# A change to a kernel

A Trainium2 kernel in raw Bass for eight cores. Each change is traced through the code before it is run; then its result is given, and at the end why.

## The inputs

From the reference program:

~~~python
D_MODEL = 1024
BATCH = 1
SEQ = 512
DEPTH = 1
HEAD_DIM = 128
GDN_HEADS = 4
GDN_QK = GDN_HEADS * HEAD_DIM
GDN_V = GDN_HEADS * HEAD_DIM
GDN_CONV = 4
GDN_CHUNK = 64
NSA_HEADS = 4
NSA_KV_GROUPS = 1
NSA_HPG = NSA_HEADS // NSA_KV_GROUPS
NSA_Q = NSA_HEADS * HEAD_DIM
NSA_KV = NSA_KV_GROUPS * HEAD_DIM
CMP_LEN = 32
CMP_STRIDE = 16
SLC_BLOCK = 64
SLC_TOPK = 16
WINDOW = 512
NSA_Q_BLOCK = 64
FORCE_SCORE = 1.0e4
MEM_LEN = 256
XA_HEADS = 4
XA_HEAD_DIM = D_MODEL // XA_HEADS
D_FF = ((8 * D_MODEL // 3 + 255) // 256) * 256
ROPE_THETA = 10000.0
LN_EPS = 1e-5
RMS_EPS = 1e-6
NEG = -1.0e30
ATTN_SCALE = HEAD_DIM ** -0.5
DN_ALPHA = (2 * DEPTH) ** 0.25
DN_BETA = (8 * DEPTH) ** -0.25
IN_SPLITS = (3 * GDN_QK, GDN_V, GDN_HEADS, GDN_HEADS, NSA_Q, 6 * NSA_KV, 3 * NSA_HEADS, D_MODEL, D_MODEL)
N_IN = sum(IN_SPLITS)
kernel_name = "hybrid_gdn_nsa_deepnorm_block"
~~~

The reference program's inputs, by name, type and shape, before any split over the cores:

~~~text
x: float32 [1, 512, 1024]
mem: float32 [1, 256, 1024]
positions: int32 [1, 512]
w_in: float32 [1, 1024, 5396]
gdn_conv_w: float32 [1, 4, 1536]
gdn_a_log: float32 [1, 4]
gdn_dt_bias: float32 [1, 4]
gdn_norm_w: float32 [1, 128]
cmp_pos_k: float32 [1, 32, 128]
cmp_pos_v: float32 [1, 32, 128]
cmp_k_w1: float32 [1, 4096, 128]
cmp_k_w2: float32 [1, 128, 128]
cmp_v_w1: float32 [1, 4096, 128]
cmp_v_w2: float32 [1, 128, 128]
w_up_gdn: float32 [1, 512, 1024]
w_up_nsa: float32 [1, 512, 1024]
w_mix_out: float32 [1, 1024, 1024]
ln1_g: float32 [1, 1024]
ln1_b: float32 [1, 1024]
xa_wq: float32 [1, 1024, 1024]
xa_wk: float32 [1, 1024, 1024]
xa_wv: float32 [1, 1024, 1024]
xa_wo: float32 [1, 1024, 1024]
ln2_g: float32 [1, 1024]
ln2_b: float32 [1, 1024]
ffn_w_gate: float32 [1, 1024, 2816]
ffn_w_up: float32 [1, 1024, 2816]
ffn_w_down: float32 [1, 2816, 1024]
ln3_g: float32 [1, 1024]
ln3_b: float32 [1, 1024]
~~~

## The kernel

This version passes the check below. Parts that the changes do not touch are left out, as marked.

~~~python
from contextlib import ExitStack
import numpy as np
import concourse.bass as bass
from concourse import mybir
F32 = mybir.dt.float32
F32R = mybir.dt.float32r
I32 = mybir.dt.int32
ALU = mybir.AluOpType
ACT = mybir.ActivationFunctionType
AX_X = mybir.AxisListType.X
NCORES = 8
P = 128
S, D, ML = 512, 1024, 256
T = S // NCORES
OWN = S - T
KD = D // P
R = S // P
H = 4
HD = 128
XH = 4
XD = D // XH
# ... lines 22 to 34 left out
COL_QG, COL_K, COL_V, COL_Z = 0, H * HD, 2 * H * HD, 3 * H * HD
COL_A = 4 * H * HD
COL_QN = COL_A + 2 * H
COL_KV6 = COL_QN + H * HD
COL_GN = COL_KV6 + 6 * HD
COL_GA = COL_GN + 3 * H
COL_GB = COL_GA + D
C_IDENT, C_UPPER, C_ONES, C_PAIR, C_LEVEL = 0, P, 2 * P, 3 * P, 4 * P
C_MASK = C_LEVEL + 2 * P
C_CMPADD, C_CMPVALID = C_MASK + S, C_MASK + S + 32
C_SEL = C_CMPVALID + 32
C_ALPHA = C_SEL + 64
C_INVF, C_SGN, C_EPSQ, C_EPSRMS, C_EPSLN = (C_ALPHA + P + n for n in range(5))
C_GROUPS = C_ALPHA + P + 5
C_VEC, C_DTB, C_ALOG = C_GROUPS + 20, C_GROUPS + 20 + 113, C_GROUPS + 20 + 117
C_HALF = C_ALOG + 4
C_NORMS = C_HALF + 4
C_ROWS = C_NORMS + 2 * P
# ... lines 53 to 59 stand in the diff
ROUND = 12582912.0
PI_SAFE = 3.1415925
# ... lines 62 to 69 stand in the diff
N_RING_STREAM = PLACE["ff", 0]
NRING = 6
FRESH = {("cmp", 1): 6, ("upb", 0): 7, ("mix", 0): 8, ("xq", 1): 9, ("xq", 2): 10, ("xq", 3): 11, ("xk", 0): 12, ("xk", 1): 13,
         ("xk", 2): 14, ("xk", 3): 15, ("xv", 0): 16, ("xv", 1): 17, ("xv", 2): 18, ("xv", 3): 19, ("ff", 11): 20}
HELD = {("ff", 12): ("upa", 0)}
NSLOT = NRING + len(FRESH)
def slots_in_order():
    slot, before, oldest = [], [], 0
    for n, load in enumerate(STREAM):
        if n < NRING or load in FRESH:
            slot.append(n if n < NRING else FRESH[load])
            before.append(None)
        elif load in HELD:
            slot.append(slot[PLACE[HELD[load]]])
            before.append(None)
        else:
            if STREAM[oldest] in HELD.values():
                oldest += 1
# ... lines 88 to 103 left out
def build(nc, xT, x_own, pos, w_abg, stream, ffn_main, ffn_rest, ffn_down, w2, memT, table, out):
    ctx = ExitStack()
    with ctx:
# ... lines 107 to 110 left out
        def reg(name, shape, at_kb, dt=F32):
            n = 4 * int(np.prod(shape[1:]))
            assert base + int(at_kb * KB) + n <= nc.sbuf_usable_end, (name, at_kb)
            return nc.alloc_sbuf_tensor_at(name, shape, dt, offset=base + int(at_kb * KB))
# ... lines 115 to 127 left out
        BT = AT + 48
        kvT = reg("kvT", [P, 2 * H, S], BT)
        nsaT = reg("nsaT", [P, 6, S], BT + 16)
        GT = BT + 28
# ... lines 132 to 136 left out
        XT = GT + 40
        Xinv = reg("Xinv", [P, H, S], XT)
        Yinv = reg("Yinv", [P, H, S], XT + 8)
        diag = reg("diag", [P, 512], XT + 16)
        diag_t = reg("diag_t", [P, 512], XT + 18)
        blkA = reg("blkA", [P, BLK * (BLK + 1)], GT)
        blkX = reg("blkX", [P, BLK * (BLK + 1)], GT + 2)
        blkZ = reg("blkZ", [P, 64], XT + 26)
        Yodd = reg("Yodd", [P, H, 2, P], XT + 16)
        Zodd = reg("Zodd", [P, H, 2, 2, T], XT + 20)
        A2Todd = reg("A2Todd", [P, 2, H, R, T], AT)
        Xodd = reg("Xodd", [P, H, R, T], AT + 16)
        Zlast = reg("Zlast", [P, H, R, T], XT + 20)
        wTneg = reg("wTneg", [P, H, S], XT + 16)
        state = reg("state", [P, H, HD], XT)
        vnew = reg("vnew", [P, H, HD], XT + 2)
        state_dec = reg("state_dec", [P, H, HD], XT + 4)
        xraw = reg("xraw", [P, KD, S], XT)
        rope_t = [reg(f"rope_t{n}", [P, S], XT + 16 + 2 * n) for n in range(4)]
        pads = reg("pads", [P, 4, S + 16], XT)
        squared = reg("squared", [P, R, P], XT + 8.5)
        sums = reg("sums", [P, R, P], GT + 8)
# ... lines 159 to 165 stand in the diff
        abgT = reg("abgT", [P, S], GT + 20)
        blk = reg("blk", [P, 2, CMP_LEN, 32], XT + 8)
        pn = reg("pn", [P, 4, S], AT + 8)
        pT = reg("pT", [P, 2, R, 2 * P], AT + 16)
        vn = reg("vn", [P, 2, S], AT + 24)
        gA = reg("gA", [P, 512], AT + 28)
        gB = reg("gB", [P, 512], AT + 30)
        xown = reg("xown", [P, 512], XT + 6)
        qraw = reg("qraw", [P, 512], XT + 16)
        znraw = reg("znraw", [P, 512], XT + 18)
        qrT = ktail[:, :, (R - 1) * P:(R - 1) * P + T + GDN_CONV - 1]
        znT = kdec[:, :, 0:P]
        qT, q_t, qrn, qn = (reg(name, [P, H, T], XT + 20 + n) for n, name in enumerate(("qT", "q_t", "qrn", "qn")))
        q_dec = reg("q_dec", [P, H, T], AT + 35)
        zT = reg("zT", [P, H, T], AT + 36)
        qnT = reg("qnT", [P, H, T], XT + 25)
        q_t2 = reg("q_t2", [P, H, T], AT + 38)
        attn = reg("attn", [P, H, T], AT + 34)
        expq = reg("expq", [P, H, T], XT + 25)
# ... lines 185 to 189 left out
        vcmp = reg("vcmp", [32, HD], AT + 32.5)
        pc = reg("pc", [P, 2, 32], AT + 33)
        pcT = reg("pcT", [32, 2 * P], AT + 39)
        w2s = reg("w2s", [P, 2, HD], XT + 24)
        o_sq = reg("o_sq", [P, H, T], AT + 39)
        obT = reg("obT", [P, H, T], AT + 38)
        gain_rows = reg("gain_rows", [P, 512], XT + 6)
# ... lines 197 to 200 left out
        xqH = reg("xqH", [P, 512], XT + 24)
# ... lines 202 to 204 left out
        qkH = reg("qkH", [P, XH, 512], XT)
        pmT = reg("pmT", [P, KD, ML], XT)
        qkT = reg("qkT", [P, KD, XH, T], AT + 28)
        px = reg("px", [P, 2, ML], BT + 26)
        pxT = reg("pxT", [P, 2, ML], XT + 24)
        silu_t = reg("silu_t", [P, FH], XT)
        hH = reg("hH", [P, FH], AT + 29.5)
        SLOT_AT = [RT + 8 * n for n in range(NRING)] + [BT + 8, BT, AT + 40, AT, BT + 16, 9.25, GT + 8, GT + 32, GT + 16, GT + 24,
                                                        XT + 8, XT + 16, AT + 8, AT + 16, GT]
# ... lines 214 to 234 left out
        pb = [banks[:, n, :] for n in range(8)]
# ... lines 236 to 246 left out
        x_hi, x_lo, w_hi, w_lo, win_ps, win_out = (sem(k) for k in ("x_hi", "x_lo", "w_hi", "w_lo", "win_ps", "win_out"))
        act_chain, dve_chain = sem("act_chain"), sem("dve_chain")
        abg_loaded, abg_t, abg_tcopied, abg_ps, abg_copied = (
            sem(k) for k in ("abg_loaded", "abg_t", "abg_tcopied", "abg_ps", "abg_copied"))
        rope_arg, rope_act, rope_done = sem("rope_arg"), sem("rope_act"), sem("rope_done")
        pads_zero, conv_done, kv_silu = sem("pads_zero"), sem("conv_done"), sem("kv_silu")
# ... lines 253 to 256 left out
        qrn_done, q_l2, qdec_done = (sem(k) for k in ("qrn_done", "q_l2", "qdec_done"))
        win_roped, blk_done, hc4_done, h_ps, h_done, kc_done, vs_ps, vs_done = (sem(k) for k in (
            "win_roped", "blk_done", "hc4_done", "h_ps", "h_done", "kc_done", "vs_ps", "vs_done"))
        gcb_ps, dmin_done, expq_done, dexp_done, dmask_done, kq_ps, attn_done, kk_ps, a2_done = (sem(k) for k in (
            "gcb_ps", "dmin_done", "expq_done", "dexp_done", "dmask_done", "kq_ps", "attn_done", "kk_ps", "a2_done"))
# ... lines 262 to 279 left out
        def used(name, i):
            return sum(load[0] != "win" for load in STREAM[:PLACE[name, i] + 1])
        def head(h, n=P):
            return slice(h * n, (h + 1) * n)
        def chunk(c):
            return slice(c * P, (c + 1) * P)
# ... lines 286 to 309 left out
        def _(sp):
            def load(n):
                name, i = STREAM[n]
                if BEFORE[n] is not None:
                    old, old_i = STREAM[BEFORE[n]]
                    if old == "win":
# ... lines 316 to 326 left out
            sp.dma_start(slots[0][:, 0:D], stream[0][:, 0:D]).then_inc(first_loaded, 16)
# ... lines 328 to 330 left out
            sp.dma_start(slots[0][:, D:2 * D], stream[0][:, D:2 * D]).then_inc(slot_loaded[0], 16)
# ... lines 332 to 340 left out
            loads(("q", 0), ("cmp", 1))
            sp.wait_ge(v_tps, H)
            loads(("cmp", 1), ("upb", 0))
            sp.wait_ge(kq_ps, 1)
            loads(("upb", 0), ("mix", 0))
            sp.wait_ge(win_ps, N_WIN)
# ... lines 347 to 367 left out
            sp.wait_ge(s_ps, 6)
            load(PLACE["ff", 11])
            sp.wait_ge(pm_ps, 4)
            loads(("ff", 12), ("down", 0))
            for j in range(JF):
                load(PLACE["down", j])
            for p in range(2):
                sp.wait_ge(ln_done, 4 + p + 1)
                sp.dma_start(out[:, part(p)], xn[:, part(p)]).then_inc(out_stored, 16)
            sp.wait_ge(out_stored, 32)
        @block.gpsimd
        def _(pool):
            for part_of_x in range(4):
                pool.wait_ge(x_loaded[part_of_x], 16)
            pool.tensor_copy(xo[:, :, :], xraw[:, :, OWN - GDN_CONV + 1:S]).then_inc(own_cut, 1)
            def w_low(n):
                pool.wait_ge(w_hi, n + 1)
                at = SLOT[PLACE["win", n // 2]]
# ... lines 386 to 397 stand in the diff
            pool.wait_ge(win_ps, N_WIN)
            pool.wait_ge(a2_done, H)
            for l in (4, 5):
                pool.tensor_copy(A2Todd[:, l % 2, :, :, :].rearrange("p h c (q b) -> p (h c q) b", b=1 << l),
                                 odd(A2T.rearrange("p h s -> p (h s)"), l)).then_inc(a2_odd, 1)
            pool.wait_ge(attn_done, 1)
            pool.dma_start(mT[:, :, :], memT).then_inc(mem_loaded, 16)
            pool.wait_ge(z_ps, H * len(LEVELS))
            pool.dma_start(xown[:, :], x_own).then_inc(xown_loaded, 16)
        @block.tensor
        def _(pe):
            mm, turn = nc.tensor.matmul, nc.tensor.transpose
            def ring_wait(name, i):
                n = PLACE[name, i]
                pe.wait_ge(slot_loaded[SLOT[n]], 16 * TURN[n])
                return slots[SLOT[n]]
            def window_gates(i):
                pe.wait_ge(abg_loaded, 16)
# ... lines 416 to 418 left out
                for g in range(4):
                    last = mm(pb[2][head(g, 32), :], abg_w[:, 4 * i + g, :], xraw[:, 4 * i + g, :], start=i == 0, stop=i == 1)
                return last
            def window_step(n, k):
                (hi, lo), c, ps = w_buffers(n), chunk(k), tile_bank(n)
# ... lines 424 to 436 left out
            def window_tile(n):
                pe.wait_ge(w_lo, n + 1)
                if n > 2:
                    pe.wait_ge(win_out, n - 1)
                for k in range(KD):
                    window_step(n, k)
            def half_load(bank, lhsT, name, i, first, last_load):
                w = ring_wait(name, i)
                for k in range(2):
                    for hf in range(2):
                        last = mm(pb[bank][head(hf, T), :], lhsT(2 * i + k), w[:, 1024 * k + 512 * hf:1024 * k + 512 * hf + 512],
# ... lines 448 to 451 left out
            def turn_memory(batch, bank):
# ... lines 453 to 456 left out
                for j in range(4):
                    last = turn(pb[bank][:, chunk(j)], mT[:, 4 * half + j, chunk(m)], ident)
# ... lines 459 to 464 left out
            def residual(bank, old):
                for hf in range(2):
                    mm(pb[bank][head(hf, T), :], alpha[:, head(hf, T)], old[:, :], start=True, stop=False)
            def turn_halves(bank_pair, src, ready, n):
                for p in range(2):
                    pe.wait_ge(ready, 2 * (n - 1) + p + 1)
                    for j in range(2):
                        last = turn(pb[bank_pair[p]][:, chunk(j)], src[:, chunk(2 * p + j)], ident)
# ... lines 473 to 475 left out
            def own_load(name, i):
                if name == "q":
                    w = ring_wait(name, i)
                    for k in range(4):
                        last = mm(pb[4][0:T + GDN_CONV - 1, :], xo[:, 4 * i + k, :], w[:, 512 * k:512 * k + 512],
                                  start=i == 0 and k == 0, stop=i == 1 and k == 3)
                    last.then_inc(ring_used, 1)
                else:
                    half_load({"zn": 5, "ga": 6, "gb": 7}[name], own, name, i, 0, 3)
            def turn_keys(h):
# ... lines 486 to 489 left out
                for c in range(R):
                    last = turn(pb[2 + h % 2][:, chunk(c)], kvT[:, h, chunk(c)], ident)
                last.then_inc(k_ps, 1)
            def turn_values(h):
# ... lines 494 to 496 left out
                for c in range(R):
                    last = turn(pb[2 + h % 2][:, chunk(c)], kvT[:, H + h, chunk(c)], ident)
# ... lines 499 to 504 left out
            def keys_keys(h):
                pe.wait_ge(*((expq_done, 3), (expq_done, 4), (a2_done, 1), (a2_done, 2))[h])
                for c in range(R):
                    last = mm(pb[2 + h % 2][:, chunk(c)], kvT[:, h, chunk(c)], kvT[:, h, chunk(c)], start=True, stop=True)
                last.then_inc(kk_ps, 1)
            def own_turns():
                n = T + GDN_CONV - 1
                pe.wait_ge(own_out, 1)
                for h in range(H):
                    last = turn(pb[4][:, head(h)][:, 0:n], qraw[0:n, head(h)], ident[0:n, 0:n])
                last.then_inc(own_turn_ps, 1)
                pe.wait_ge(own_out, 2)
                for h in range(H):
                    last = turn(pb[5][:, head(h)], znraw[:, head(h)], ident)
                last.then_inc(own_turn_ps, 1)
            def compress(half):
                w = [ring_wait("cmp", 2 * half + n) for n in range(2)]
                for l in range(16):
                    for n in range(2):
                        g = 2 * n + l % 2
                        last = mm(pb[4][head(g, 32), 0:P], blk[:, n, 16 * half + l, :], w[n][:, chunk(l)],
# ... lines 526 to 534 left out
            window_tile(2)
            window_tile(3)
            window_tile(4)
            pe.wait_ge(own_cut, 1)
            own_load("q", 0)
            pe.wait_ge(abg_tcopied, 1)
            pe.wait_ge(cst_loaded, 16)
            for c in range(R):
                mm(pb[3][:, head(c, 20)], abgT[:, chunk(c)], groups, start=True, stop=True)
            mm(pb[3][0:T, 80:100], abgT[:, OWN:S], groups, start=True, stop=True).then_inc(abg_ps, 1)
            window_tile(5)
            own_load("q", 1)
            window_tile(6)
            own_load("zn", 0)
# ... lines 549 to 553 left out
            window_tile(7)
            own_load("zn", 1)
            turn_keys(0)
            turn_keys(1)
            window_tile(8)
            turn_keys(2)
            turn_keys(3)
            own_load("zn", 2)
            own_load("zn", 3)
            window_tile(9)
            turn_values(0)
            turn_values(1)
            own_load("ga", 0)
            turn_values(2)
            turn_values(3)
            own_load("ga", 1)
            own_turns()
            window_tile(10)
            decay_sums(0)
            decay_sums(1)
# ... lines 574 to 602 stand in the diff
                mm(pb[4 + i], q_rows(i % 2), nsaT[:, 4 + i // 2, :], start=True, stop=True).then_inc(s_ps, 1)
            def half_products(n, h):
                for c in range(R):
                    last = mm(pb[5][head(c % 2, T), head(2 * h + c // 2, T)], A2Todd[:, LEVELS[n] % 2, h, c, :],
                              even(Xinv[:, h, chunk(c)], LEVELS[n]), start=True, stop=True)
                last.then_inc(z_ps, 1)
            def turn_odd(n, k, h):
                pe.wait_ge(x_odd, H * n + k + 1)
                for m in range(2):
                    last = turn(pb[h][:, chunk(m)], Xodd[:, h, 2 * m:2 * m + 2, :].rearrange("p c j -> p (c j)"), ident)
                last.then_inc(y_ps, 1)
            def merge(n, k, h):
                pe.wait_ge(yi_done, H * n + k + 1)
                pe.wait_ge(zi_done, H * n + k + 1)
                for m in range(2):
                    last = mm(pb[h][:, chunk(m)], Yodd[:, h, m, :], Zodd[:, h, m, :, :].rearrange("p g j -> p (g j)"),
                              start=True, stop=True)
                last.then_inc(x_ps, 1)
            def turn_branch_values(n):
                pe.wait_ge(own_out, 3 + n)
                for c in range(R):
                    last = turn(pb[6 + n][:, chunk(c)], nsaT[:, 2 + n, chunk(c)], ident)
# ... lines 625 to 631 left out
            pe.wait_ge(win_out, N_WIN)
            for h in range(H):
                turn_odd(0, h, h)
            own_load("gb", 3)
# ... lines 636 to 651 left out
            pe.wait_ge(win_roped, 2)
# ... lines 653 to 657 left out
            for h in range(H):
                pe.wait_ge(xi_done, H + h + 1)
                for c in range(R):
                    last = turn(pb[h][:, chunk(c)], Xinv[:, h, chunk(c)], ident)
                last.then_inc(y_ps, 1)
            pe.wait_ge(kc_done, 3)
            for g in range(2):
                last = mm(pb[6][:, head(g, 32)], q_rows(g), kcmpT[:, :], start=True, stop=True)
            last.then_inc(cs_ps, 1)
            scores(1)
            for h in range(H):
                pe.wait_ge(yi_done, 2 * H + h + 1)
                for c in range(R):
                    last = mm(pb[h][T:P, head(c, T)], A2T[:, h, c * P + T:(c + 1) * P], even(Xinv[:, h, chunk(c)], 6),
# ... lines 672 to 675 left out
            for h in range(H):
                pe.wait_ge(zi_done, 2 * H + h + 1)
                for c in range(R):
                    last = mm(pb[h][0:T, head(c, T)], Zlast[T:P, h, c, :], Yinv[T:P, h, c * P + T:(c + 1) * P],
# ... lines 680 to 683 left out
            for h in range(H):
                pe.wait_ge(yi_done, 3 * H + h + 1)
                for c in range(1, R):
                    last = mm(pb[h][:, chunk(c)], kdec[:, h, chunk(c)], Yinv[:, h, chunk(c)], start=True, stop=True)
                last.then_inc(wt_ps, 1)
            def turn_probs(i):
                pe.wait_ge(s_p, i + 1)
                for k in range(R):
                    last = turn(pb[4 + i][:, chunk(k)], pn[:, i, chunk(k)], ident)
                last.then_inc(pt_ps, 1)
            def v_intra(c):
                if c >= 2:
                    pe.wait_ge(v_done, 2 * (c - 1))
                for h in range(H):
                    last = mm(pb[c % 2][:, head(h)], Yinv[:, h, chunk(c)], vnat[:, h, chunk(c)],
# ... lines 699 to 701 left out
            def branch(b, ks):
                pe.wait_ge(pt_done, 2 * b + 2)
                for k in ks:
                    last = mm(ob, vn[:, b, chunk(k)], pT[:, b, k, :], start=False, stop=(b, k) == (1, R - 1))
# ... lines 706 to 709 left out
            for c in range(R):
                if c:
                    for h in range(H):
                        if h % 2 == 0:
                            pe.wait_ge(st_done, 2 * (c - 1) + h // 2 + 1)
                        last = mm(pb[c % 2][:, head(h)], wTneg[:, h, chunk(c)], state[:, h, :], start=False,
                                  stop=h == H - 1)
                    last.then_inc(v_ps, 1)
                if c == 0:
                    pe.wait_ge(cs_p, 2)
                    for g in range(2):
                        last = turn(pb[3][0:32, chunk(g)], pc[:, g, :], ident)
# ... lines 722 to 727 left out
                if c < R - 1:
                    for h in range(H):
                        if h % 2 == 0:
                            pe.wait_ge(v_done, 2 * c + h // 2 + 1)
                        last = mm(pb[2][:, head(h)], ktail[:, h, chunk(c)], vnew[:, h, :], start=True, stop=True)
# ... lines 733 to 738 left out
            for h in range(H):
                mm(pb[3][:, head(h, T)], state[:, h, :], q_dec[:, h, :], start=h == 0, stop=False)
            pe.wait_ge(v_done, 2 * R)
            for h in range(H):
                last = mm(pb[3][:, head(h, T)], vnew[:, h, :], attn[:, h, :], start=False, stop=h == H - 1)
# ... lines 744 to 756 left out
            def norm_rows(n, v):
                rows = slice(32 * (n - 1), 32 * (n - 1) + KD)
                for j in range(4):
                    for hf in range(2):
                        pick = ident[rows, rows][:, 4 * hf + j:4 * hf + j + 1].to_broadcast([KD, T])
                        last = mm(pb[NORM_BANKS[n - 1][v]][head(hf, T), chunk(j)], pick,
# ... lines 763 to 782 left out
            def turn_qk(h):
                pe.wait_ge(qk_done, h + 1)
                for j in range(4):
                    last = turn(pb[h][:, chunk(j)], qkH[:, h, chunk(j)], ident)
# ... lines 787 to 792 left out
            def turn_px(g):
                pe.wait_ge(s_p, 4 + g + 1)
                for m in range(2):
                    last = turn(pb[7][:, chunk(m)], px[:, g, chunk(m)], ident)
                last.then_inc(pt_ps, 1)
            def mix_memory(g, ks):
                pe.wait_ge(pt_done, 4 + g + 1)
                for k in ks:
                    for m in range(2):
                        at = (k % 2) * ML + g * P
                        last = mm(pb[k // 2][:, at:at + P], mN[:, m, chunk(k)], pxT[:, m, chunk(g)], start=m == 0, stop=m == 1)
# ... lines 804 to 824 left out
            for n in range(4):
                w = ring_wait("xv", n)
                pe.wait_ge(pm_done, n + 1)
                for k in range(2):
                    i = 2 * n + k
                    for c in range(2):
                        for hf in range(2):
                            h = 2 * hf + c
                            last = mm(pb[7][head(hf, T), head(c, XD)], pmT[:, i, head(h, T)],
# ... lines 834 to 839 left out
            for k in range(KD):
                x = xnT[:, k % 4, k // 4, :]
                for i in range(3):
# ... lines 843 to 845 left out
                    if i < 2:
                        for b in range(2):
                            for hf in range(2):
                                last = mm(pb[FF_BANK[i][b]][head(hf, T), :], x, w[:, 1024 * b + 512 * hf:1024 * b + 512 * hf + 512],
                                          start=k == 0, stop=k == KD - 1)
                    else:
                        for u in range(2):
                            for hf in range(2):
                                last = mm(pb[FF_BANK[u][2]][head(hf, T), 0:FB[2]], x,
                                          w[:, 768 * u + 384 * hf:768 * u + 384 * hf + 384], start=k == 0, stop=k == KD - 1)
                    last.then_inc(ring_used, 1)
            for i in range(3):
                pe.wait_ge(ff_done, i + 1)
                for j in range(4 * i, min(4 * i + 4, JF)):
                    last = turn(pb[HT_BANK[i]][:, chunk(j % 4)], hH[:, chunk(j)], ident)
                last.then_inc(ht_ps, 1)
            residual(7, xn)
            for j in range(JF):
# ... lines 864 to 866 left out
                for f in range(2):
                    for hf in range(2):
                        last = mm(pb[7][head(hf, T), :], hT[:, j, f, :],
# ... lines 870 to 874 left out
        def _(act):
# ... lines 876 to 878 left out
            def w_high(n):
                if n >= N_WIN:
                    return
                at = PLACE["win", n // 2]
                if n == 0:
                    act.wait_ge(first_loaded, 16)
                else:
                    act.wait_ge(slot_loaded[SLOT[at]], 16 * TURN[at])
                if n >= 3:
                    act.wait_ge(win_ps, n - 1)
                act.activation(w_buffers(n)[0], slots[SLOT[at]][:, (n % 2) * KD * P:(n % 2 + 1) * KD * P],
                               ACT.Copy).then_inc(w_hi, 1)
            def tile_out(n):
                act.wait_ge(win_ps, n + 1)
                if n < 2 * H:
                    act.wait_ge(pads_zero, 1)
                    if n >= 4:
                        act.wait_ge(conv_done, n - 3)
# ... lines 897 to 903 stand in the diff
                if k == X_PARTS[1]:
                    w_high(1)
                act.wait_ge(x_loaded[sum(k >= first for first in X_PARTS[1:])], 16)
                act.activation(xh[:, k, :], xraw[:, k, :], ACT.Copy).then_inc(x_hi, 1)
            w_high(2)
            w_high(3)
            tile_out(0)
            tile_out(1)
            act.wait_ge(abg_t, 1)
            act.activation(abgT[:, :], pb[2], ACT.Copy).then_inc(abg_tcopied, 1)
            tile_out(2)
            act.wait_ge(cst_loaded, 16)
            act.wait_ge(abg_t, 1)
            act.activation(pick_r[:, :, :], cst[:, C_ROWS + 4:C_ROWS + 8].unsqueeze(2).to_broadcast([P, H, P]), ACT.Copy)\
               .then_inc(pick_done, 1)
            act.wait_ge(rope_arg, 1)
            act.activation(cosT[:, :], rope_t[1][:, :], ACT.Sin).then_inc(rope_act, 1)
            act.activation(sinX[:, :], rope_t[0][:, :], ACT.Sin).then_inc(rope_act, 1)
# ... lines 922 to 924 left out
            act.activation(kvT[:, 0:H, :], kvT[:, 0:H, :], ACT.Silu).then_inc(kv_silu, 1)
# ... lines 926 to 934 left out
            def key_squares(h):
# ... lines 936 to 938 left out
                for c in range(R):
                    u = c * H + h
                    last = act.activation(squared[:, c, :], pb[2 + h % 2][:, chunk(c)], ACT.Square, accum_out=ss[:, u:u + 1])
# ... lines 942 to 959 left out
            act.activation(kvT[:, H:2 * H, :], kvT[:, H:2 * H, :], ACT.Silu).then_inc(kv_silu, 1)
            act.wait_ge(ring_used, used("q", 1))
            act.activation(qraw[0:T + GDN_CONV - 1, :], pb[4][0:T + GDN_CONV - 1, :], ACT.Copy).then_inc(own_out, 1)
            act.wait_ge(ring_used, used("zn", 3))
            act.activation(znraw[:, :], pb[5], ACT.Copy).then_inc(own_out, 1)
            tile_out(9)
            act.wait_ge(own_turn_ps, 1)
            act.wait_ge(kn_done, 2 * H)
            act.activation(qrT, pb[4].rearrange("p (h t) -> p h t", h=H)[:, :, 0:T + GDN_CONV - 1], ACT.Copy).then_inc(own_turned, 1)
            act.wait_ge(own_turn_ps, 2)
            act.activation(znT, pb[5].rearrange("p (h t) -> p h t", h=H), ACT.Copy).then_inc(own_turned, 1)
            tile_out(10)
            for h in range(H):
                act.wait_ge(dmin_done, h + 1)
                act.activation(expq[:, h, :], pb[2 + h % 2][:, OWN:S], ACT.Exp).then_inc(expq_done, 1)
                act.activation(decay[:, h, :], decay[:, h, :], ACT.Exp).then_inc(dexp_done, 1)
            act.wait_ge(conv_done, 2 * H + 1)
            act.activation(qT[:, :, :], qT[:, :, :], ACT.Silu).then_inc(kv_silu, 1)
# ... lines 978 to 983 stand in the diff
            act.activation(qrn[:, :, :], qrn[:, :, :], ACT.Exp, scale=-0.5).then_inc(qrn_done, 1)
            act.wait_ge(a2_done, H)
            for a in range(2):
                out_piece, in_piece = diag_pieces(a)
                act.activation(out_piece, in_piece, ACT.Copy).then_inc(diag_cut, 1)
            tile_out(12)
            act.wait_ge(x_zero, 1)
            act.wait_ge(diag_back, 1)
            for a in range(2):
                out_piece, in_piece = inverse_pieces(a)
                act.activation(out_piece, in_piece, ACT.Copy).then_inc(blk_inv, 1)
            tile_out(13)
            act.wait_ge(ring_used, used("cmp", 3))
            act.activation(hc4[:, :], pb[4][:, 0:P], ACT.Copy).then_inc(hc4_done, 1)
            act.wait_ge(ring_used, used("ga", 3))
            act.activation(gA[:, :], pb[6], ACT.Sigmoid).then_inc(own_out, 1)
            def odd_turned(n, k, h):
                act.wait_ge(y_ps, H * n + k + 1)
# ... lines 1002 to 1004 left out
            act.wait_ge(ring_used, used("gb", 3))
# ... lines 1006 to 1020 left out
            def cmp_exp(g):
                act.wait_ge(cs_sub, g + 1)
                act.activation(pc[:, g, :], pc[:, g, :], ACT.Exp, scale=HD ** -0.5,
                               accum_out=nst[:, 14 + g:15 + g]).then_inc(cs_exp, 1)
            def score_exp(i):
                act.wait_ge(s_max, i + 1)
                act.activation(pn[:, i, :], pn[:, i, :], ACT.Exp, bias=nst[:, i:i + 1], scale=HD ** -0.5,
# ... lines 1028 to 1036 left out
            def probs_turned(i):
                act.wait_ge(pt_ps, i + 1)
                act.activation(pT[:, i // 2, :, chunk(i % 2)], pb[4 + i].rearrange("p (k q) -> p k q", k=R), ACT.Copy)\
# ... lines 1040 to 1052 left out
            act.activation(o_sq[:, :, :], pb[1][:, 0:H * T].rearrange("p (h t) -> p h t", h=H), ACT.Sqrt,
                           scale=1.0 / HD, bias=eps_rms).then_inc(orn_done, 1)
# ... lines 1055 to 1094 left out
            for g in range(2):
# ... lines 1096 to 1099 left out
                act.activation(pxT[:, :, chunk(g)], pb[7][:, 0:ML].rearrange("p (m q) -> p m q", m=2),
# ... lines 1101 to 1117 left out
        def _(dve):
            ch = Chain(dve, dve_chain)
            dve.memset(zeros[:, :], 0.0).then_inc(zeroed, 1)
            def w_low(n):
                dve.wait_ge(w_hi, n + 1)
                hi, lo = w_buffers(n)
                dve.tensor_tensor(lo, slots[SLOT[PLACE["win", n // 2]]][:, (n % 2) * D:(n % 2 + 1) * D], hi.bitcast(F32),
                                  ALU.subtract).then_inc(w_lo, 1)
            w_low(0)
            for k in range(KD):
                if k == X_PARTS[1]:
                    w_low(1)
                dve.wait_ge(x_hi, k + 1)
                dve.tensor_tensor(xl[:, k, :], xraw[:, k, :], xh[:, k, :].bitcast(F32), ALU.subtract).then_inc(x_lo, 1)
            w_low(2)
# ... lines 1133 to 1150 left out
            def conv(n):
                dve.wait_ge(win_out, n + 1)
                col = H + n
                ch.link(dve.tensor_scalar(kvT[:, n, :], pads[:, n % 4, 13:13 + S], vecT[:, col:col + 1], None, ALU.mult))
                for tap in range(1, GDN_CONV):
                    c = 3 * H * tap + col
                    ins = dve.scalar_tensor_tensor(out=kvT[:, n, :], in0=pads[:, n % 4, 13 + tap:13 + tap + S],
                                                   scalar=vecT[:, c:c + 1], in1=kvT[:, n, :], op0=ALU.mult, op1=ALU.add)
# ... lines 1159 to 1164 left out
            dve.tensor_scalar(sinX[:, :], sinX[:, :], sgn, None, ALU.mult).then_inc(rope_done, 1)
# ... lines 1166 to 1190 left out
            ch.link(dve.reciprocal(gsig, gsig))
            conv(5)
            dve.wait_ge(gc_ps, 1)
            dve.tensor_copy(gcgl, pb[2][:, 0:32]).then_inc(gc_done, 1)
            dve.wait_ge(gc_done, 1)
            dve.tensor_tensor(etail, gcgl[:, 16:32], gcgl[:, 0:16], ALU.subtract).then_inc(gc_done, 1)
            dve.tensor_tensor(sums[:, :, :], pb[2][:, P:2 * P].unsqueeze(1).to_broadcast([P, R, P]),
                              cst[:, C_ROWS:C_ROWS + R].unsqueeze(2).to_broadcast([P, R, P]), ALU.mult).then_inc(sums_made, 1)
            conv(6)
            dve.wait_ge(sums_hi, 1)
            lower = slice(P // 2, P)
            dve.tensor_tensor(sums_r[lower, :], sums.rearrange("p c i -> p (c i)")[lower, :], sums_r[lower, :].bitcast(F32),
                              ALU.subtract).then_inc(sums_lo, 1)
            conv(7)
            def rope(x3, cosb, sinb, t, done):
                n2 = P // 2
                ch.do(dve.tensor_tensor(t[0:n2], x3[n2:P], sinb(n2, P), ALU.mult))
                ch.link(dve.tensor_tensor(t[n2:P], x3[0:n2], sinb(0, n2), ALU.mult))
# ... lines 1209 to 1215 stand in the diff
            def per_unit(v, h):
                return v.rearrange("p (c h) -> p c h", h=H)[:, :, h:h + 1].to_broadcast([P, R, P])
            dve.wait_ge(scal_act, 6)
            for h in range(H):
                dve.wait_ge(ss_done, h + 1)
                ps = units(pb[2 + h % 2])
                dve.tensor_tensor(units(kdec[:, h, :])[:, 1:R], ps[:, 1:R], per_unit(egc, h)[:, 1:R], ALU.mult).then_inc(kn_done, 1)
                dve.tensor_tensor(units(ktail[:, h, :])[:, 0:R - 1], ps[:, 0:R - 1], per_unit(etail, h)[:, 0:R - 1],
                                  ALU.mult).then_inc(kn_done, 1)
# ... lines 1225 to 1242 stand in the diff
                    ins = dve.tensor_tensor(qT[:, :, :], qT[:, :, :], q_t[:, :, :], ALU.add)
                    if tap < GDN_CONV - 1:
                        ch.link(ins)
                    else:
                        ins.then_inc(conv_done, 1)
            own_conv()
# ... lines 1249 to 1259 stand in the diff
                    u = c * H + h
# ... lines 1261 to 1268 stand in the diff
                dve.wait_ge(dmask_done, h + 1)
                dve.wait_ge(kk_ps, h + 1)
                for c in range(R):
                    u = c * H + h
                    last = dve.scalar_tensor_tensor(out=A2T[:, h, chunk(c)], in0=pb[2 + h % 2][:, chunk(c)],
                                                    scalar=beta[:, u:u + 1], in1=decay[:, h, chunk(c)], op0=ALU.mult, op1=ALU.mult)
                last.then_inc(a2_done, 1)
            def inverse_of_blocks():
                half_of = [cst[:, C_HALF + n:C_HALF + n + 1] for n in range(4)]
                dve.wait_ge(a2_done, H)
                for a in (2, 3):
                    ch.do(dve.tensor_copy(*diag_pieces(a)))
                dve.wait_ge(qrn_done, 1)
                dve.tensor_tensor(qn[:, :, :], qT[:, :, :], qrn[:, :, :], ALU.mult).then_inc(q_l2, 1)
                ch.wait()
                dve.wait_ge(diag_cut, 2)
                ch.link(dve.transpose(diag_t[:, :], diag[:, :]))
                pieces = diag_t.rearrange("p (i b j) -> p b i j", b=2, j=BLK)
# ... lines 1287 to 1339 left out
            dve.wait_ge(win_ps, N_WIN)
# ... lines 1341 to 1343 left out
            dve.wait_ge(kq_ps, 1)
# ... lines 1345 to 1347 left out
            dve.tensor_tensor(q_dec[:, :, :], qn[:, :, :], expq[:, :, :], ALU.mult).then_inc(qdec_done, 1)
            def masked(i):
# ... lines 1350 to 1352 left out
                dve.tensor_scalar(nst[:, i:i + 1], nst[:, 24 + i:25 + i], -HD ** -0.5, None, ALU.mult).then_inc(s_max, 1)
# ... lines 1354 to 1368 left out
            def spread(n, h):
                dve.wait_ge(z_ps, H * n + H)
                dve.tensor_tensor(Zodd[:, h, :, :, :],
                                  pb[5][:, chunk(h)].rearrange("p (n j) -> p n j", n=2).unsqueeze(2).to_broadcast([P, 2, 2, T]),
# ... lines 1373 to 1402 left out
            for g in range(2):
                ch.link(dve.tensor_tensor(pc[:, g, :], pb[6][:, head(g, 32)], cmpadd, ALU.add))
# ... lines 1405 to 1419 left out
            for c in range(R):
# ... lines 1421 to 1423 left out
                for p in range(2):
                    two = slice(2 * p, 2 * p + 2)
                    dve.tensor_tensor(vnew[:, two, :], pb[c % 2][:, part(p)].rearrange("p (h d) -> p h d", h=2),
                                      beta[:, c * H + 2 * p:c * H + 2 * p + 2].unsqueeze(2).to_broadcast([P, 2, HD]),
                                      ALU.mult).then_inc(v_done, 1)
                if c < R - 1:
# ... lines 1430 to 1438 left out
                    if c < R - 2:
                        dve.wait_ge(st_done, 2 * c + 2)
                        ch.link(dve.tensor_tensor(state_dec[:, :, :], state[:, :, :],
                                                  egl[:, (c + 1) * H:(c + 2) * H].unsqueeze(2).to_broadcast([P, H, HD]), ALU.mult))
# ... lines 1443 to 1502 left out
def constant_table(core, vecs, dt_bias, a_log, norms):
# ... lines 1504 to 1506 left out
    for v, a in enumerate(norms):
        rows, at = 32 * (v // 2), C_NORMS + P * (v % 2)
        t[rows:rows + KD, at:at + P] = a.reshape(KD, P)
# ... lines 1510 to 1522 left out
    before = S - (core + 1) * T
    key, own = np.arange(S)[None, :], OWN + i % T
    t[:, C_MASK:C_MASK + S] = np.where((key <= own) & (key >= before), 0.0, NEG)
    n = np.arange(32)[None, :]
    valid = (CMP_STRIDE * n >= before) & (CMP_STRIDE * n + CMP_LEN - 1 <= own) & (n < N_CMP)
    t[:, C_CMPADD:C_CMPADD + 32] = np.where(valid, 0.0, NEG)
    t[:, C_CMPVALID:C_CMPVALID + 32] = valid
    s = np.arange(64)[None, :]
    t[:, C_SEL:C_SEL + 64] = (i // 64 == s // 32) & (i % 32 == s % 32)
    t[:, C_ALPHA:C_ALPHA + P] = ALPHA * (i == j)
    t[:, C_GROUPS:C_GROUPS + 20] = i % 32 == np.arange(20)[None, :]
    half = P // 2
    inv = np.float32(10000.0) ** (-np.arange(half, dtype=np.float32) / np.float32(half))
    t[:, C_INVF] = np.concatenate([inv, inv])
    t[:, C_SGN] = np.where(np.arange(P) < half, 1.0, -1.0)
    t[:, C_EPSQ], t[:, C_EPSRMS], t[:, C_EPSLN] = RMS_EPS * P, RMS_EPS, LN_EPS
    return t
def in_halves(a):
    return np.ascontiguousarray(np.concatenate([a[:, :D // 2], a[:, D // 2:]], axis=0))
def weight_stream(w_in, cmp_k_w1, cmp_v_w1, w_up_gdn, w_up_nsa, w_mix_out, xa_wq, xa_wk, xa_wv, xa_wo):
# ... lines 1543 to 1549 stand in the diff
    zn = np.concatenate([w_in[:, COL_Z:COL_Z + H * HD], w_in[:, COL_QN:COL_QN + H * HD]], axis=1)
    cmp = np.stack([cmp_k_w1, cmp_v_w1]).reshape(2, 2, 16, P, P).transpose(1, 0, 3, 2, 4).reshape(4, P, 2048)
    loads = {"win": window, "q": q, "zn": rows(zn), "ga": rows(w_in[:, COL_GA:COL_GA + D]),
             "gb": rows(w_in[:, COL_GB:COL_GB + D]), "cmp": cmp, "upb": rows(w_up_nsa), "upa": rows(w_up_gdn),
             "mix": rows(w_mix_out), "xq": rows(xa_wq), "xk": rows(xa_wk.T), "xv": rows(xa_wv), "xo": rows(xa_wo)}
    return np.ascontiguousarray(np.stack([loads[name][i] for name, i in STREAM[:N_RING_STREAM]]))
def kernel(x, mem, positions, w_in, gdn_conv_w, gdn_a_log, gdn_dt_bias, gdn_norm_w, cmp_pos_k, cmp_pos_v,
           cmp_k_w1, cmp_k_w2, cmp_v_w1, cmp_v_w2, w_up_gdn, w_up_nsa, w_mix_out, ln1_g, ln1_b,
           xa_wq, xa_wk, xa_wv, xa_wo, ln2_g, ln2_b, ffn_w_gate, ffn_w_up, ffn_w_down, ln3_g, ln3_b):
    import concourse.bacc as bacc
    from concourse.bass_utils import run_bass_kernel_spmd
    x, mem, positions, w_in = (np.asarray(a) for a in (x, mem, positions, w_in))
    w = w_in[0]
    stream = weight_stream(w, *(np.asarray(a)[0] for a in (cmp_k_w1, cmp_v_w1, w_up_gdn, w_up_nsa, w_mix_out, xa_wq, xa_wk,
                                                           xa_wv, xa_wo)))
    gate, up, down = (np.asarray(a)[0] for a in (ffn_w_gate, ffn_w_up, ffn_w_down))
    halves = [a.reshape(KD, P, 2, FH) for a in (gate, up)]
    wide = np.stack([a[..., 0:1024].reshape(KD, P, 2, 2, 512).transpose(0, 1, 3, 2, 4) for a in halves], axis=1)
    ffn_main = np.ascontiguousarray(wide.reshape(2 * KD, P, 2048))
    ffn_rest = np.ascontiguousarray(np.stack([a[..., 1024:] for a in halves], axis=2).reshape(KD, P, 4 * FB[2]))
    ffn_down = np.ascontiguousarray(down.reshape(2, JF, P, D).transpose(1, 2, 0, 3).reshape(JF, P, 2 * D))
    logits = np.concatenate([w[:, COL_A:COL_A + 2 * H], w[:, COL_GN:COL_GN + 3 * H]], axis=1)
    norms = [np.asarray(a)[0] for a in (ln1_g, ln1_b, ln2_g, ln2_b, ln3_g, ln3_b)]
    shared = {
        "w_abg": np.ascontiguousarray(np.pad(logits, ((0, 0), (0, 12))).reshape(KD, P, 32).transpose(1, 0, 2)),
        "stream": stream, "ffn_main": ffn_main, "ffn_rest": ffn_rest, "ffn_down": ffn_down,
        "w2": np.ascontiguousarray(np.stack([np.asarray(cmp_k_w2)[0], np.asarray(cmp_v_w2)[0]], axis=1)),
        "memT": np.ascontiguousarray(mem[0].T.reshape(KD, P, ML).transpose(1, 0, 2)),
    }
    vecs = np.concatenate([np.asarray(gdn_conv_w)[0].reshape(-1, P), np.asarray(cmp_pos_k)[0], np.asarray(cmp_pos_v)[0],
                           np.asarray(gdn_norm_w)], axis=0)
    in_maps = []
    for core in range(NCORES):
        end = (core + 1) * T
        window = np.zeros((S, D), x.dtype)
# ... lines 1585 to 1587 left out
        in_maps.append({
            "xT": np.ascontiguousarray(window.T.reshape(KD, P, S).transpose(1, 0, 2)),
# ... lines 1590 to 1595 left out
    out = nc.dram_tensor("out", (P, D // 2), F32, kind="ExternalOutput").ap()
# ... lines 1597 to 1599 left out
    for core in range(NCORES):
# ... lines 1601 to 1603 left out
~~~

## The check

Each version is built for the chip and then run in the instruction-level simulator with its race detector on. The run must end, and the outputs must be finite and agree with the reference within bounds. A version can fail by a data race, a semaphore race, a deadlock, NaN or inf, wrong values, a read of memory that it has not written, or a refusal by the build. The simulator fills memory that was never written with NaN and refuses most reads of bytes that still belong to an earlier tile.

## Change 1, to the kernel above

~~~diff
--- before.py
+++ after.py
@@ -53,7 +53,7 @@
 C_END = C_ROWS + 8
 BLK = 16
 LEVELS = (4, 5, 6)
-NSA_AT = (4, 5, 0, 1, 2, 3)
+NSA_AT = (0, 1, 4, 5, 2, 3)
 TWO_PI = 6.283185307179586
 PI_1, PI_2 = 6.28125, 0.0019350051879882812
 PI_3 = TWO_PI - PI_1 - PI_2
@@ -62,8 +62,8 @@
 N_WIN = 14
 X_PARTS = (0, 2, 5, 7, 8)
 STREAM = [("win", 0), ("win", 1), ("win", 2), ("q", 0), ("win", 3), ("q", 1), ("zn", 0), ("zn", 1), ("win", 4), ("zn", 2),
-          ("zn", 3), ("win", 5), ("ga", 0), ("ga", 1), ("ga", 2), ("win", 6), ("ga", 3),
-          ("gb", 0), ("gb", 1), ("cmp", 0), ("cmp", 1), ("cmp", 2), ("cmp", 3), ("gb", 2), ("gb", 3)]
+          ("zn", 3), ("win", 5), ("ga", 0), ("ga", 1), ("ga", 2), ("ga", 3), ("gb", 0), ("cmp", 0), ("cmp", 1), ("win", 6),
+          ("gb", 1), ("cmp", 2), ("cmp", 3), ("gb", 2), ("gb", 3)]
 STREAM += [(name, i) for name, loads in (("upb", 2), ("upa", 2), ("mix", 4), ("xq", 4), ("xk", 4),
                                          ("xv", 4), ("xo", 4), ("ff", 3 * KD), ("down", JF)) for i in range(loads)]
 PLACE = {load: n for n, load in enumerate(STREAM)}
@@ -159,7 +159,7 @@
         sums_r = reg("sums_r", [P, R * P], GT + 10, F32R)
         pick_r = reg("pick_r", [P, H, P], GT + 12, F32R)
         g_rows = reg("g_rows", [P, P], GT + 14)
-        rope_w = reg("rope_w", [P, S], XT + 20.5)
+        rope_w = reg("rope_w", [P, S], XT + 16)
         posi = reg("posi", [P, S], GT, I32)
         zeros = reg("zeros", [P, 256], GT + 24)
         abg_w = reg("abg_w", [P, KD, 32], GT + 8)
@@ -386,12 +386,13 @@
                 pool.tensor_tensor(wlo[:, n % 2, :], slots[at][:, (n % 2) * KD * P:(n % 2 + 1) * KD * P],
                                    whi[:, n % 2, :].bitcast(F32), ALU.subtract).then_inc(w_lo, 1)
             pool.wait_ge(w_lo, 3)
-            for n in range(3, N_WIN - 1):
+            for n in range(3, N_WIN - 2):
                 w_low(n)
             for h in range(H):
                 pool.wait_ge(dexp_done, h + 1)
                 pool.affine_select(out=decay[:, h, :], in_=decay[:, h, :], compare_op=ALU.is_ge, fill=0.0,
                                    base=0, pattern=[[0, R], [1, P]], channel_multiplier=-1).then_inc(dmask_done, 1)
+            w_low(N_WIN - 2)
             w_low(N_WIN - 1)
             pool.wait_ge(conv_done, 2 * H)
             pool.memset(Xinv[:, :, :], 0.0).then_inc(x_zero, 1)
@@ -574,29 +575,29 @@
             own_load("ga", 2)
             decay_sums(2)
             decay_sums(3)
+            own_load("ga", 3)
             window_tile(11)
             pe.wait_ge(own_turned, 2)
             pe.wait_ge(sq_done, 1)
             mm(pb[5][:, 0:H * T], ones, q_t.rearrange("p h t -> p (h t)"), start=True, stop=True).then_inc(sq_ps, 1)
             keys_keys(0)
             keys_keys(1)
-            own_load("ga", 3)
             own_load("gb", 0)
-            keys_keys(2)
-            keys_keys(3)
-            window_tile(12)
-            own_load("gb", 1)
-            pe.wait_ge(q_l2, 1)
-            pe.wait_ge(qrn_done, 1)
-            for h in range(H):
-                last = mm(pb[5][:, head(h, T)], kvT[:, h, chunk(R - 1)], qn[:, h, :], start=True, stop=True)
-            last.then_inc(kq_ps, 1)
             pe.wait_ge(own_turned, 1)
             pe.wait_ge(blk_done, 5)
             compress(0)
-            window_tile(13)
+            keys_keys(2)
+            keys_keys(3)
+            own_load("gb", 1)
             compress(1)
             own_load("gb", 2)
+            window_tile(12)
+            pe.wait_ge(q_l2, 1)
+            pe.wait_ge(qrn_done, 1)
+            for h in range(H):
+                last = mm(pb[5][:, head(h, T)], kvT[:, h, chunk(R - 1)], qn[:, h, :], start=True, stop=True)
+            last.then_inc(kq_ps, 1)
+            window_tile(13)
             def q_rows(g):
                 return qnT[:, 2 * g:2 * g + 2, :].rearrange("p h t -> p (h t)")
             def scores(i):
@@ -897,7 +898,7 @@
                     act.activation(pads[:, n % 4, 16:16 + S], tile_bank(n), ACT.Copy).then_inc(win_out, 1)
                 else:
                     act.activation(nsaT[:, NSA_AT[n - 2 * H], :], tile_bank(n), ACT.Copy).then_inc(win_out, 1)
-                if n > 1:
+                if 1 < n < N_WIN - 4:
                     w_high(n + 2)
             w_high(0)
             for k in range(KD):
@@ -978,6 +979,8 @@
             act.wait_ge(kv_silu, 3)
             act.activation(q_t[:, :, :], qT[:, :, :], ACT.Square).then_inc(sq_done, 1)
             tile_out(11)
+            w_high(N_WIN - 2)
+            w_high(N_WIN - 1)
             act.wait_ge(sq_ps, 1)
             ch.link(act.activation(qrn[:, :, :], pb[5][:, 0:H * T].rearrange("p (h t) -> p h t", h=H), ACT.Ln,
                                    scale=float(HD), bias=eps_q))
@@ -1209,7 +1212,7 @@
                 ch.link(dve.tensor_tensor(x3, x3, cosb, ALU.mult))
                 dve.tensor_tensor(x3, x3, t, ALU.add).then_inc(done, 1)
             def rope_keys(i):
-                dve.wait_ge(win_out, 2 * H + i + 1)
+                dve.wait_ge(win_out, 2 * H + 2 + i + 1)
                 if i:
                     dve.wait_ge(win_roped, i)
                 rope(nsaT[:, 4 + i, :], cosT[:, :], lambda a, b: sinX[a:b, :], rope_w[:, :], win_roped)
@@ -1225,18 +1228,14 @@
             ch.link(dve.tensor_scalar(beta, ss, RMS_EPS, None, ALU.add))
             ch.link(dve.tensor_tensor(beta, beta, s_eb, ALU.mult))
             ch.link(dve.reciprocal(beta, beta))
-            dve.wait_ge(rope_done, 1)
-            rope_keys(0)
             dve.wait_ge(scal_act, 7)
             for h in range(H):
                 dve.wait_ge(v_tps, h + 1)
                 dve.tensor_tensor(units(vnat[:, h, :]), units(pb[2 + h % 2]), per_unit(vscale, h), ALU.mult).then_inc(vn_done, 1)
-            rope_keys(1)
             def own_conv():
                 def tap_of(tap):
                     return vecT[:, 3 * H * tap:3 * H * tap + H].unsqueeze(2).to_broadcast([P, H, T])
                 dve.wait_ge(own_turned, 1)
-                dve.wait_ge(win_roped, 2)
                 ch.link(dve.tensor_tensor(qT[:, :, :], qrT[:, :, 0:T], tap_of(0), ALU.mult))
                 for tap in range(1, GDN_CONV):
                     ch.link(dve.tensor_tensor(q_t[:, :, :], qrT[:, :, tap:tap + T], tap_of(tap), ALU.mult))
@@ -1249,11 +1248,13 @@
             nv = GDN_CONV * 3 * H
             dve.memset(blk[:, :, :, N_CMP:32], 0.0).then_inc(blk_done, 1)
             def blocks(n):
-                dve.wait_ge(win_out, 2 * H + 2 + n + 1)
+                dve.wait_ge(win_out, 2 * H + n + 1)
                 for a in range(2):
                     seg = nsaT[:, n, :].rearrange("p (m l) -> p l m", l=CMP_STRIDE)[:, :, a:a + N_CMP]
                     place = vecT[:, nv + 32 * n + 16 * a:nv + 32 * n + 16 * a + 16].unsqueeze(2).to_broadcast([P, 16, N_CMP])
                     dve.tensor_tensor(blk[:, n, 16 * a:16 * a + 16, 0:N_CMP], seg, place, ALU.add).then_inc(blk_done, 1)
+            blocks(0)
+            blocks(1)
             for h in range(H):
                 dve.wait_ge(gcb_ps, h + 1)
                 for c in range(R):
@@ -1261,8 +1262,9 @@
                     last = dve.tensor_scalar(decay[:, h, chunk(c)], pb[2 + h % 2][:, chunk(c)], gcgl[:, u:u + 1], 0.0,
                                              ALU.subtract, ALU.min)
                 last.then_inc(dmin_done, 1)
-            blocks(0)
-            blocks(1)
+            dve.wait_ge(rope_done, 1)
+            rope_keys(0)
+            rope_keys(1)
             def level(l):
                 return const(C_LEVEL + (l - 4) * P).rearrange("p (g j) -> p g j", g=2)
             for h in range(H):
@@ -1543,7 +1545,7 @@
     def rows(w):
         k = w.shape[0] // P
         return w.reshape(k // 2, 2, P, D).transpose(0, 2, 1, 3).reshape(k // 2, P, 2 * D)
-    kv6 = w_in[:, COL_KV6:COL_KV6 + 6 * HD].reshape(D, 6, HD)[:, [2, 4, 0, 1, 3, 5]].reshape(D, 6 * HD)
+    kv6 = w_in[:, COL_KV6:COL_KV6 + 6 * HD].reshape(D, 6, HD)[:, [0, 1, 2, 4, 3, 5]].reshape(D, 6 * HD)
     window = np.concatenate([w_in[:, COL_K:COL_V + H * HD], kv6], axis=1)
     window = window.reshape(KD, P, N_WIN // 2, 2, P).transpose(2, 1, 3, 0, 4).reshape(N_WIN // 2, P, 2 * D)
     q = w_in[:, 0:H * HD].reshape(2, 4, P, 512).transpose(0, 2, 1, 3).reshape(2, P, 2048)
~~~

### Trace

**Step 1. The hunks.**
- `NSA_AT` goes from (4,5,0,1,2,3) to (0,1,4,5,2,3).
- `STREAM`: ga3, gb0, cmp0 and cmp1 move ahead of win 6.
- `rope_w` moves from XT+20.5 to XT+16 (2 KB).
- Pool: `w_low(12)` moves behind the `affine_select` loop.
- PE: ga3 goes before tile 11; compress(0), gb1, compress(1) and gb2 go before tile 12; the key-query product (bank 5) goes between tiles 12 and 13.
- Act: `tile_out` calls `w_high(n+2)` only for `1 < n < 10`; `w_high(12)` and `w_high(13)` follow `tile_out(11)`.
- DVE: both `rope_keys` move behind the `dmin_done` loop, and both `blocks` move ahead of it. Their `win_out` thresholds change, and `own_conv` loses its `win_roped` wait.
- `kv6` columns become [0,1,2,4,3,5].

**Step 2. Do the projections land where they did?** Before: columns 2,4,0,1,3,5 went to nsaT 4,5,0,1,2,3. After: 0,1,2,4,3,5 go to 0,1,4,5,2,3. Both give 0→0, 1→1, 2→4, 4→5, 3→2, 5→3. `blocks(n)` waits `win_out` 9 and 10, which are tiles 8 and 9 (nsaT 0 and 1). `rope_keys(i)` waits 11 and 12, which are tiles 10 and 11 (nsaT 4 and 5). Thresholds match.

**Step 3. Does `ring_used` still count in stream order?** `used` counts non-window loads in `STREAM` order. The new order is q0 q1 zn0–zn3 ga0–ga3 gb0 cmp0 cmp1 gb1 cmp2 cmp3 gb2 gb3. PE issues q0, q1, zn0–zn3, ga0, ga1, ga2, ga3, gb0, compress(0), gb1, compress(1), gb2, and later gb3. Equal, so waits such as `used("cmp", 3)` and `used("ga", 3)` stand for the right products.

**Step 4. Slots.** With six ring slots and cmp1 in slot 6, the reuse pairs are: 14 ga2 after 8 win4; 15 ga3 after zn2; 16 gb0 after zn3; 17 cmp0 after win5; 18 cmp1 fresh; 19 win6 after ga0; 20 gb1 after ga1; 21 cmp2 after ga2; 22 cmp3 after ga3; 23 gb2 after gb0; 24 gb3 after cmp0. Each predecessor is consumed by PE before its successor is needed.

Win6 now sits behind `sp.wait_ge(v_tps, H)`, which by its name counts the value transposes, issued before tile 10. Slot 6 is BT+8, the value half of `kvT`, guarded by that same wait.

Further on, upb1, upa0 and upa1 take slots 6, 0 and 1 instead of 0, 1 and 6. From index 21 to 24 the slots are unchanged. ff12 follows upa0 through `HELD`. The late SP waits are left out, so no more is read from them; `BEFORE` is derived from the same table.

**Step 5. Window conversion.** Act: `tile_out(2)` to `tile_out(9)` issue `w_high(4)` to `w_high(11)`, then 12 and 13 are explicit. `w_high(12)` waits `win_ps` 11 and `w_high(13)` waits 12; both hold after `tile_out(11)` waited 12. Each buffer n%2 is free, since tile n−2 has finished. Pool does 3 to 11, then the four selects, then 12 and 13, in the order of `w_hi`. None is skipped or doubled.

**Step 6. Can the engines wait in a ring?**
- DVE: `own_conv` needs `own_turned` 1; `blocks` needs `win_out` 10. Act runs `tile_out(9)` before its `own_turned` copies, so both come.
- DVE's `dmin` follows. Act reaches `expq` after `tile_out(10)`, which also gives `rope_keys(0)` its 11.
- `rope_keys(1)` needs 12. Act first finishes the exponentials of the four heads (fed by `dmin`, ahead of rope on DVE), then the query SiLU and square, then `tile_out(11)`. PE's tile 11 needs `w_lo` 12, which pool gives before its select loop.
- PE's `keys_keys(2)` waits `a2_done` 1, which now follows `rope_keys(1)`. PE has issued tile 11 before it, so there is no ring.
- Act's `w_high(12)` needs win6: ga0 used, and cmp0 behind win5's conversion. Those precede it, and `sq_ps` does not depend on it.
- PE's tile 12 needs `w_lo` 13: pool's selects need only `dexp_done` 4, which act has already issued.
- After tile 12 PE waits `q_l2`. DVE gives it after `a2_done` 4 and `qrn_done`; neither needs tile 13.
- Act's `tile_out(12)` waits `win_ps` 13, which tile 12 gives before PE's `q_l2` wait.

No cycle found.

**Step 7. `rope_w` at XT+16..18.** `rope_t[0]`, `qraw`, `diag`, `Yodd`, `wTneg` and slot 17 (xv1) share the bytes.
- `rope_t[0]`: is act still reading it for the sine? `rope_done` 1 is set by the DVE operation on `sinX`, after act's sine result, and is waited before `rope_keys(0)`.
- `qraw`: written by act, read by PE's `own_turns`. DVE's `own_conv` waited `own_turned` 1, which act sets after `own_turn_ps` 1. The read is over.
- `diag`: DVE and act write pieces only after `a2_done` 4, incremented by DVE instructions behind both ropes. The Trainium skill's tensor-engine page describes the vector engine's queue as strict FIFO, and the four-chunk `last.then_inc(a2_done, 1)` relies on the same order.

Within the pair, `rope_keys(1)` waits `win_roped` 1.

**Step 8. Was the removed `win_roped` 2 wait still needed?** It protected `qT` at XT+20 from `rope_w` at XT+20.5..22.5. `rope_w` ends at XT+18 now, so no shared bytes remain. PE's later reads of nsaT 4 and 5 keep `pe.wait_ge(win_roped, 2)`.

**Step 9. `blk` at XT+8..16 earlier.** `pads` reaches XT+8.25; its last readers are DVE's own convolutions. `squared` (XT+8.5..10.5) is act's; DVE has waited `ss_done` for all four heads. `xraw`'s pool read is behind `own_cut`, which PE waited before q0, and that chain leads to `own_turned` 1. Nothing live is overwritten. `blk_done` reaches 1+2+2 = 5 before compress(0).

**Step 10. PSUM.** compress writes bank 4 after `own_turned` 1, when act's copy out of it is over. Between its two halves PE writes banks 2, 3 and 7 only, so the open group is not cleared. In bank 5 the key-query product still follows `qrn_done` and `q_l2`, after act read the squared sums. `keys_keys` keeps its waits. `kq_ps` still marks the last printed use of the `kvT` keys before upb0 lands at BT, because `keys_keys(3)` is earlier on PE.

**Step 11. Weighing.** No fault is found in the printed lines. The riskiest new access is `rope_w` over `qraw`, closed by `dve.wait_ge(own_turned, 1)` in `own_conv`. What remains is the altered slots of upb1, upa0 and upa1 against buffers and SP waits that are left out. The forecast is a pass.

Verdict before the run: it passes the check (chance of passing: 82 in 100).

### Result

The version passed the check.

## Why change 1 passed

A near version failed with a data race:

~~~text
RaceCondition: Single-core race (core 0)
READ(qT_108) without proper synchronization with prior op WRITE(rope_w_94) which is DVE instruction #117, but this READ is only synchronized with DVE instructions through #116.
Prior Instruction I-2466 : DVE TensorTensor wait:S[win_out]>=11 out=[dt.float32@rope_w_94_set:[[512, 64], [1, 512]]] in=[dt.float32@nsaT_61_set+198656:[[3072, 64], [1, 512]], dt.float32@sinX_52_set+32768:[[512, 64], [1, 512]]] op=AluOpType.mult  update:S[dve_chain]++1
[cut]
~~~

From that version to this one:

~~~diff
--- before.py
+++ after.py
@@ -160,5 +160,5 @@
         pick_r = reg("pick_r", [P, H, P], GT + 12, F32R)
         g_rows = reg("g_rows", [P, P], GT + 14)
-        rope_w = reg("rope_w", [P, S], XT + 20.5)
+        rope_w = reg("rope_w", [P, S], XT + 16)
         posi = reg("posi", [P, S], GT, I32)
         zeros = reg("zeros", [P, 256], GT + 24)
~~~

The easiest place to break was the scratch of the two `rope_keys`. `qT` lies at XT+20 to 21 KB, and the next buffers, `q_t` and `qrn`, reach 23. The old `rope_w` at XT+20.5 to 22.5 crossed all three. In the earlier kernel both ropes ran before `own_conv`, whose `dve.wait_ge(win_roped, 2)` held `qT` back until the scratch was dead. The change drops that wait and runs the ropes after `own_conv`, while act still uses `qT`. What keeps it right is `rope_w = reg("rope_w", [P, S], XT + 16)`, ending at XT+18.

The near version differs only in that line. Its message pairs a read of `qT_108` with the write of `rope_w_94` by DVE #117, which waits `S[win_out]>=11`, so it is the first operation of `rope_keys(0)`. The reader's line is cut. It is likely act's in-place SiLU on `qT`: act had waited `conv_done` and `dmin_done` 4, and the `dmin` loop ends just before the ropes, which fits "through #116".

At XT+16 the earlier tenant `qraw` is finished: `own_conv` waited `own_turned` 1, which act sets after `own_turn_ps` 1. The deciding rule comes from the message: a read of bytes that an earlier instruction of another engine wrote needs a wait that reaches that instruction.

On a chip. No chip run of this version is shown, and a pass in the simulator leaves that open.

The trace in hindsight. The forecast was right. Step 8 decided it: it found that the removed wait guarded `qT` against `rope_w` at XT+20.5 to 22.5, and that the move to XT+16, where it ends at XT+18, removes the overlap. The near run confirms that the overlap mattered. One sentence of step 4 is false as worded, without effect on the verdict: it has PE consume every predecessor, but the slots of win4 and win5 are read by act in `w_high` and by pool in `w_low`, and PE reads only the converted buffers. Step 7's claim that `rope_done` follows act's sine rests on left-out waits, and step 4 takes `v_tps` by its name and leaves the later slots of upb1, upa0 and upa1 open; the pass settles these doubts for the simulator only.

To carry over. When a producer and its scratch buffer are moved past another stage and the wait between them is dropped, compare the scratch's byte range with every buffer live at the new place, including those another engine is still reading.
